# A change to a kernel

A Trainium2 kernel in raw Bass. Each change is traced through the code before it is run; then its result is given, and at the end why.

## The inputs

From the reference program:

~~~python
D_MODEL = 1024
BATCH = 1
SEQ = 256
DEPTH = 1
D_MIX = D_MODEL
D_CONV = D_MIX // 2
D_RET = D_MIX - D_CONV
N_RET_HEADS = 4
RET_HEAD_DIM = D_RET // N_RET_HEADS
CONV_WIDTH = 31
CHUNK = 128
D_FF = ((8 * D_MODEL // 3 + 255) // 256) * 256
D_PLE = 256
ROPE_BASE = 10000.0
EPS = 1e-6
D_IN = 2 * D_CONV + 4 * D_RET
DEPTH_2 = 2
GRID_W = 64
CTX_LEN = 256
N_MIXERS = 2
HEAD_DIM = 64
DA_HEADS = D_MODEL // (2 * HEAD_DIM)
NA_HEADS = D_MODEL // HEAD_DIM
NA_WIN_ROWS = 8
NA_WIN_COLS = 16
D_FF_2 = ((8 * D_MODEL + 3 * 256 - 1) // (3 * 256)) * 256
ROPE_THETA = 10000.0
Q_BLOCK = 128
_drawn_inputs = setup_inputs
def setup_inputs(seed=0):
    out = dict(first_inputs(seed))
    for name, value in second_inputs(seed + 1).items():
        if name != "x":
            out[name + "_2"] = value
    return out
def setup_inputs(seed=0):
    import zlib
    import numpy as np
    out = dict(_drawn_inputs(seed))
    spreads = {}
    factors = {'mix_pre_norm': 4.377,
     'conv_dw_b': 4.599,
     'conv_ln_w': 8.0,
     'conv_ln_b': 8.0,
     'mix_post_norm': 7.416,
     'ffn_pre_norm': 7.502,
     'ffn_post_norm': 8.0,
     'ple_post_norm': 8.0,
     'ada_b_2': 4.408,
     'norm_mix_2': 8.0,
     'norm_ffn_2': 5.067,
     'da_lambda_q1_2': 7.526,
     'da_lambda_k1_2': 8.0,
     'da_subln_2': 8.0,
     'na_rpb_2': 200.0,
     'norm_final_2': 23.274}
    for name, (base, spread) in spreads.items():
        noise = np.random.default_rng([zlib.crc32(name.encode()), seed]).standard_normal(out[name].shape)
        drawn = base * np.exp(spread * noise) if base else spread * noise
        out[name] = __import__('jax').numpy.asarray(drawn.astype(out[name].dtype))
    for name, factor in factors.items():
        out[name] = (out[name] * factor).astype(out[name].dtype)
    return out
~~~

## The kernel

This version passes the check below. Parts that the changes do not touch are left out, as marked.

~~~python
from contextlib import ExitStack
import numpy as np
import concourse.bass as bass
from concourse import mybir
F32 = mybir.dt.float32
F32R = mybir.dt.float32r
BF16 = mybir.dt.bfloat16
ALU = mybir.AluOpType
ACT = mybir.ActivationFunctionType
AX_X = mybir.AxisListType.X
P = 128
D = 1024
KT = D // P
SEQ = 256
NT = 2 * SEQ
# ... lines 16 to 19 left out
SLOTS = 4
# ... lines 21 to 24 left out
NA_H = 16
# ... lines 26 to 30 left out
class Phase:
    def __init__(self, name, step0, steps, pair0):
        self.name, self.step0, self.steps, self.pair0 = name, step0, steps, pair0
        self.per_pair = 3 if name.startswith("dn") else 1
        self.body = 1 if name == "pp" else 2 * self.per_pair
        self.iters = steps // self.body
        self.pairs = 0 if name == "pp" else steps // self.per_pair
def plan():
    out, step, pair = {}, 0, 0
    for name, steps in PHASES:
        out[name] = ph = Phase(name, step, steps, pair)
        step += steps
        pair += ph.pairs
    return out, step
PH, STEPS = plan()
UNITS = 2 * STEPS
PP0 = 2 * PH["pp"].step0
PP_ROW = 2 * PH["pg"].step0 - 2
PP_BANKS = (0, 1, 0, 7)
Q0, QP0 = 2 * PH["q0"].step0, PH["q0"].pair0
CHUNKS, CHUNK = 4, 6
WOVEN = CHUNK * (CHUNKS - 1)
ATT0 = 3 * DA_H
def chunk_unit(n):
    j, m, half = n // CHUNK, n % CHUNK // 2, n % 2
# ... lines 56 to 61 stand in the diff
NORMS = ["pre1", "c0", "post1", "fpre1", "fpost1", "ple1", "m0", "f0", "m1", "f1", "final"]
PCOLS = [("mix_pre", KT), ("mix_post", KT), ("ffn_pre", KT), ("ffn_post", KT), ("ple_post", KT), ("final", KT),
         ("n_mix", 2 * KT), ("n_ffn", 2 * KT), ("ada_b", 96), ("conv_w", CONV_T * CONV_W), ("conv_b", CONV_T),
         ("ln_w", CONV_T), ("ln_b", CONV_T), ("subln", 1), ("lam", 256)]
PAT = {}
_at = 0
# ... lines 68 to 82 left out
def section(l, part):
    return KT * ([0, 1, 4, 2, 3, 5][part] if l == 0 else part)
# ... lines 85 to 97 left out
def build(nc, wall, wada, cond, xin, pin, par, tab, tab_ret, tab_rope, tab_mask, rpb, out):
    with ExitStack() as ctx:
        sems = {}
        def S(name):
            if name not in sems:
                sems[name] = ctx.enter_context(nc.semaphore(name))
            return sems[name]
# ... lines 105 to 110 left out
        def at(name, shape, offset, dt=F32):
            size = 4 * int(np.prod(shape[1:]))
            assert offset + size <= base + arena_bytes, (name, offset + size - base - arena_bytes)
            return nc.alloc_sbuf_tensor_at(name, shape, dt, offset=offset)
# ... lines 115 to 118 left out
        class Region:
            def __init__(self, offset, size):
                self.o, self.end = offset, offset + size
            def take(self, name, shape, dt=F32):
                o = self.o
                self.o = (o + 4 * int(np.prod(shape[1:])) + 31) // 32 * 32
                assert self.o <= self.end, (name, self.o - self.end)
                return at(name, shape, o, dt)
        h = sb("h", [P, KT, NT])
        xs_at = cursor[0]
        xh = sb("xh", [P, KT, NT], F32R)
        xl = sb("xl", [P, KT, NT], F32R)
        y = sb("y", [P, KT, NT])
        y_at = cursor[0] - 4 * KT * NT
        raw = sb("raw", [P, SLOTS, HALF, 256])
        wh = sb("wh", [P, SLOTS, HALF, 256], F32R)
        wl = sb("wl", [P, SLOTS, HALF, 256], F32R)
# ... lines 136 to 140 left out
        mod = sb("mod", [P, 2, 48, 2])
        gsc = sb("gsc", [P, 2, 2, KT, 2])
        lam4 = sb("lam4", [P, 8])
        eps = sb("eps", [P, 1])
        idle = sb("idle", [P, 1])
        big_at = cursor[0]
        BIG = 4 * FT * NT * 2
        assert big_at + BIG <= base + arena_bytes, big_at + BIG - base - arena_bytes
# ... lines 149 to 154 stand in the diff
        sil = at("sil", [P, 2, NT], y_at)
        ft = at("ft", [P, 2, NT], y_at + 8 * NT)
        r = Region(big_at, BIG)
        u = r.take("u", [P, 16, SEQ])
        vb = r.take("vb", [P, 2, 512])
        up = r.take("up", [P, CONV_T, CONV_W - 1 + SEQ])
        cy = r.take("cy", [P, CONV_T, SEQ])
        sw = r.take("sw", [P, 8, SEQ])
        st = r.take("st", [P, RET_H, 384])
        on = r.take("on", [P, 2, RET_H, P])
        dt_ = r.take("dt_", [P, RET_H, 384])
        rcs = r.take("rcs", [P, 2, SEQ])
        ssq = r.take("ssq", [P, 8])
        csb = at("csb", [P, 2, D], big_at + BIG - 8 * D)
        ada = at("ada", [P, ADA_SLOTS, D], big_at + BIG - 8 * D - 4 * D * ADA_SLOTS)
        ada_late = at("ada_late", [P, 2, D], y_at + 8 * D)
        spare = (prm_at + 4 * PAT["lam"][0] + 31) // 32 * 32
        unread = nc.alloc_sbuf_tensor_at("unread", [P, D], BF16, offset=spare)
        assert r.o <= big_at + BIG - 8 * D - 4 * D * ADA_SLOTS and spare + 2 * D <= base + arena_bytes
        mix = at("mix", [P, KT, SEQ], y_at)
        r = Region(big_at + 8 * FT * SEQ, BIG - 8 * FT * SEQ - 4 * D * (ADA_SLOTS + 2))
        ptf = r.take("ptf", [P, 2, SEQ])
# ... lines 177 to 195 left out
        q1 = r.take("q1", [P, KT, SEQ])
        k1 = r.take("k1", [P, KT, NT])
        v1 = r.take("v1", [P, 4, D])
        bias = r.take("bias", [P, 2, NA_H, SEQ])
# ... lines 200 to 206 left out
        ps = ctx.enter_context(nc.psum_tensor("ps", [P, 8, 512], F32))
        landed = [S(f"landed{k}") for k in range(SLOTS)]
        hi_ready, lo_ready = S("hi_ready"), S("lo_ready")
# ... lines 210 to 212 left out
        bank_free = S("bank_free")
        def sums(name):
            return rstd_ps if name == "c0" else sums_ps
        def pair_banks(j, n, wide=False):
            if n == SEQ and wide:
                return ps[:, 2 * j:2 * j + 2, 0:SEQ]
            if n == SEQ:
                return ps[:, j, :].rearrange("p (a b) -> p a b", a=2)
            return ps[:, 2 * j:2 * j + 2, :]
        def tile_bank(j, o, n, wide=False):
# ... lines 223 to 227 left out
        rstd_ps, sums_ps, acc_ps = ps[:, 4, :], ps[:, 7, 0:NT // P], ps[:, 7, SEQ:NT]
# ... lines 229 to 233 left out
        def run(eng, ph, body, peel=0):
# ... lines 235 to 241 left out
        def pair_done(eng, ph, i, pair):
            eng.wait_ge(units_done, i * (2 * ph.body) + (2 * ph.step0 + 2 * ph.per_pair * (pair + 1) + SLOTS))
        def steps(eng, iters, per, depth, step):
# ... lines 245 to 260 left out
        class Link:
# ... lines 262 to 267 left out
            def steps(self, iters, per, depth, links, step):
# ... lines 269 to 280 left out
        def _(sp):
            def load(u_, slot, at_=None):
                sp.wait_ge(lo_ready, u_ + 1)
                sp.dma_start(raw[:, slot, :, :], wall[u_ if at_ is None else at_, :, :, :]).then_inc(landed[slot], 16)
            def swap_halves(j):
                sp.wait_ge(bank_free, QP0 + 3 * j + 2 + 2)
                for b in range(4):
                    src, dst = slice(32 * b, 32 * b + 32), slice(32 * (b ^ 1), 32 * (b ^ 1) + 32)
                    for m in range(2):
                        sp.dma_start(sww[dst, m, 2 * j:2 * j + 2, :], qk[src, m, 2 * j:2 * j + 2, 0:SEQ]).then_inc(S("swap_in"), 16)
            def load_ada(name, i, s, moved=0):
                per, slots, a0, _ = ADA_WOVEN[name]
                n = 2 * per
                if s < slots and last_tenant(name, s) is not None:
                    sp.wait_ge(ada_used, last_tenant(name, s) + 1 + ADA_SLOTS)
                sp.wait_ge(ada_used, i * n + (a0 + s + 1 + ADA_SLOTS - slots))
                if name == "gu0" and s == 0:
                    sp.wait_ge(S("xl_ready"), XL_COUNT["f0"])
                row = ada_row(i * n + a0 + s) if isinstance(i, int) else i * n + (a0 + s + moved)
                sp.dma_start(ada_slot(name, s % slots), wada[row, :, :]).then_inc(ada_landed[s % slots], 16)
            def load_bias(t, rr, kr):
                src = bass.AP(rpb.tensor, (kr + 7 - 2 * t - rr) * 31 + 15 - 63, [[1, 64], [15 * 31, NA_H], [1, 64]])
                sp.dma_start(bias[64 * rr:64 * rr + 64, t, :, 64 * kr:64 * kr + 64], src).then_inc(S("bias_in"), 16)
# ... lines 304 to 340 left out
            sp.dma_start(h[:, :, 0:SEQ], xin[:, :, 0:SEQ]).then_inc(S("x_in"), 16)
            sp.dma_start(csb[:], bass.AP(cond.tensor, 0, [[0, P], [D, 2], [1, D]])).then_inc(S("cond_in"), 16)
            for s in range(2):
                load(s, s)
            sp.dma_start(prm[:], par).then_inc(S("prm_in"), 16)
            sp.dma_start(ident[:], tab).then_inc(S("tab_in"), 16)
# ... lines 347 to 350 left out
            for u_ in range(2, 2 * PH["in_u"].steps):
                load(u_, u_ % SLOTS)
                if u_ >= 2:
                    load_ada("in_u", 0, u_ - 2)
            sp.dma_start(h[:, :, SEQ:NT], xin[:, :, SEQ:NT]).then_inc(S("ctx_in"), 16)
            at_ = 2 * PH["in_u"].steps
            for name in list(ADA_WOVEN)[1:]:
                if name == "gu0":
                    stream(at_, Q0)
                    for n in range(CHUNKS * CHUNK):
                        if n % CHUNK == 4 and n >= 10:
                            swap_halves((n - 10) // CHUNK)
                        load(Q0 + n, (Q0 + n) % SLOTS, chunk_unit(n))
                    at_ = Q0 + CHUNKS * CHUNK
                    for u_ in range(at_, at_ + 8):
                        if u_ == at_ + 4:
                            swap_halves(CHUNKS - 1)
                        load(u_, u_ % SLOTS)
                    at_ += 8
                if at_ < 2 * PH[name].step0:
                    stream(at_, 2 * PH[name].step0)
                at_ = 2 * (PH[name].step0 + PH[name].steps)
                stream(2 * PH[name].step0, at_, name)
            bias_unit = 2 * PH["q1"].step0 + SLOTS
            stream(at_, bias_unit)
# ... lines 376 to 381 stand in the diff
            stream(bias_unit + 16, UNITS)
            for k in range(0, KT, 4):
                sp.wait_ge(S("final_ready"), k + 4)
                sp.dma_start(out[:, k:k + 4, :], y[:, k:k + 4, 0:SEQ]).then_inc(S("stored"), 16)
            sp.wait_ge(S("stored"), 32)
        @block.gpsimd
        def _(pool):
            def low(u_, slot):
                pool.wait_ge(hi_ready, u_ + 1)
                nc.gpsimd.tensor_tensor(wl[:, slot, :, :], raw[:, slot, :, :], wh[:, slot, :, :].bitcast(F32),
                                        ALU.subtract).then_inc(lo_ready, 1)
            pool.sem_inc(lo_ready, SLOTS)
            nc.gpsimd.memset(eps[:], EPS).then_inc(S("consts"), 1)
            nc.gpsimd.memset(ones[:], 1.0).then_inc(S("consts"), 1)
            def lows(u0, u1):
                with pool.Fori(0, (u1 - u0) // SLOTS) as i:
                    for s in range(SLOTS):
                        low(i * SLOTS + (u0 + s), (u0 + s) % SLOTS)
                for u_ in range(u0 + (u1 - u0) // SLOTS * SLOTS, u1):
                    low(u_, u_ % SLOTS)
            ends = [Q0 + CHUNK, 2 * PH["wo1"].step0]
            first = 2 * PH["out"].step0
# ... lines 404 to 406 left out
            for part, tiles in enumerate((slice(0, 4), slice(4, 6))):
# ... lines 408 to 413 left out
                nc.gpsimd.tensor_tensor(at_u, at_u, sw[:, tiles, :], ALU.add).then_inc(S("ret_roped"), 1)
            def input_lows(src, xh0):
                for k in range(KT):
                    pool.wait_ge(S("xh_ready"), xh0 + k + 1)
                    nc.gpsimd.tensor_tensor(xl[:, k, 0:SEQ], src[:, k, 0:SEQ], xh[:, k, 0:SEQ].bitcast(F32), ALU.subtract)\
                        .then_inc(S("xl_ready"), 1)
# ... lines 420 to 425 left out
            def rotate(head):
                hh, hd = head % 2, head
                pool.wait_ge(bank_free, QP0 + 3 * (head // 2) + 2 + 2)
# ... lines 429 to 445 left out
                nc.gpsimd.tensor_tensor(qkl[:, hh, :, 0:SEQ], qkr[:, hh, :, 0:SEQ], qkh[:, hh, :, 0:SEQ].bitcast(F32),
                                        ALU.subtract).then_inc(S("qkr_ready"), 1)
            pool.wait_ge(S("rope_in"), 16)
            for j in range(CHUNKS):
                for head in (2 * j, 2 * j + 1):
                    u_ = Q0 + CHUNK * (j + 1) + head % 2
# ... lines 452 to 457 left out
            pool.wait_ge(bank_free, PH["v1"].pair0 + 2)
# ... lines 459 to 472 left out
        def _(act):
            def high(u_, n, slot):
                act.wait_ge(landed[slot], n * 16)
                act.wait_ge(units_done, u_ + 1)
                nc.scalar.activation(wh[:, slot, :, :], raw[:, slot, :, :], ACT.Copy).then_inc(hi_ready, 1)
            def high_step(ph, i, j):
                for half in range(2):
                    c = 2 * (ph.step0 + j + 1) + half
                    if isinstance(i, int) and c + 2 * ph.body * i >= UNITS:
                        return
                    high(i * (2 * ph.body) + c, i * (2 * ph.body // SLOTS) + (c // SLOTS + 1), c % SLOTS)
            def second_step(ph):
                for half in range(2):
                    u_ = 2 * (ph.step0 + 1) + half
# ... lines 487 to 498 left out
            def root(name, n, t0=0):
                act.wait_ge(S("sum_ready"), NORMS.index(name) + 1)
                nc.scalar.activation(rcol[:, t0 // P:n // P], sums(name)[:, t0 // P:n // P], ACT.Sqrt, scale=1.0 / D,
                                     bias=eps[:, 0:1]).then_inc(S("root_ready"), 1)
            def square_pair(ph, name, n, p, src=None):
# ... lines 504 to 510 left out
                elif n == NT and p == 3:
                    for o in range(2):
                        if o == 0:
                            act.wait_ge(S("tile_ready"), 1 + (name == "m1"))
                        else:
                            act.wait_ge(bank_free, ph.pair0 + p + 3)
                        nc.scalar.activation(new[:, o, :], src[:, 2 * p + o, 0:n], ACT.Square).then_inc(S("sq_new"), 1)
                    return
                else:
                    act.wait_ge(bank_free, ph.pair0 + p + 3)
                    src = src[:, 2 * p:2 * p + 2, 0:n]
                nc.scalar.activation(new, src, ACT.Square).then_inc(S("sq_new"), 2)
            def stream_summed(ph, name, n, src=None):
# ... lines 524 to 536 left out
                for u_ in ahead[1:]:
                    high(u_, u_ // SLOTS + 1, u_ % SLOTS)
            def norm(name, src, n, h_count=None, t0=0):
                preload(ACT.Sqrt)
                for k in range(KT):
                    if h_count is not None:
# ... lines 543 to 545 left out
            def split(sem, count0, src, n, scale=None, between=None):
                for k in range(KT):
                    if between and k in between:
                        between[k](k // 2)
                    act.wait_ge(S(sem), count0 + k + 1)
                    nc.scalar.activation(xh[:, k, 0:n], src[:, k, 0:n], ACT.Copy,
                                         scale=1.0 if scale is None else scale[:, k:k + 1]).then_inc(S("xh_ready"), 1)
            def split_shifted(count0, l, shift, n):
                for k in range(KT):
                    act.wait_ge(S("xr_ready"), count0 + k + 1)
                    for c in range(n // SEQ):
# ... lines 557 to 562 stand in the diff
                nc.scalar.activation(sq[:, k, 0:SEQ], h[:, k, 0:SEQ], ACT.Square).then_inc(S("sq_ready"), 1)
            act.wait_ge(S("cond_in"), 16)
            nc.scalar.activation(csb[:], csb[:], ACT.Silu).then_inc(S("cond_ready"), 1)
            act.wait_ge(S("consts"), 2)
            preload(ACT.Sqrt)
            root("pre1", SEQ)
            for u_ in range(2):
                high(u_, 1, u_)
            split("xr_ready", 0, y, SEQ, par_ap("mix_pre"))
# ... lines 572 to 577 left out
            def take(ph, i, j, dst, src, func):
                pair_done(act, ph, i, j)
                act.wait_ge(bank_free, i * 2 + (ph.pair0 + j + 2))
                settled(act)
                nc.scalar.activation(dst, src, func).then_inc(bank_free, 1)
            for j in range(2):
                high_step(PH["in_u"], 0, j)
# ... lines 585 to 589 left out
            def take_qkg(i):
                gate = isinstance(i, int)
                if gate:
                    act.wait_ge(bank_free, PH["in_f"].pair0 + 4 + 2)
# ... lines 594 to 619 left out
            nc.scalar.activation(ssq[:], ssq[:], ACT.Sqrt, scale=1.0 / P, bias=eps[:, 0:1]).then_inc(S("ret_root"), 1)
# ... lines 621 to 625 left out
            for c in range(CONV_T):
                nc.scalar.activation(mix[:, c, :], cy[:, c, :], ACT.Silu, scale=par_ap("ln_w", c, 1),
                                     bias=par_ap("ln_b", c, 1)).then_inc(S("mix_conv"), 1)
                act.wait_ge(S("mix_conv"), c + 1)
                nc.scalar.activation(xh[:, c, 0:SEQ], mix[:, c, :], ACT.Copy).then_inc(S("xh_ready"), 1)
            act.wait_ge(S("mix_ret"), 1)
            for c in range(CONV_T, KT):
                nc.scalar.activation(xh[:, c, 0:SEQ], mix[:, c, :], ACT.Copy).then_inc(S("xh_ready"), 1)
# ... lines 634 to 637 left out
            def take_pp(pair):
                if pair < 3:
                    act.wait_ge(S("pp_ready"), pair + 1)
                else:
                    act.wait_ge(units_done, PP0 + 2 + SLOTS)
# ... lines 643 to 650 left out
            def gate_up(ph, n, f0):
                def body(i, ahead=0):
                    for j in range(2):
# ... lines 654 to 658 left out
                        act.wait_ge(bank_free, i * 2 + (ph.pair0 + j + 3))
# ... lines 660 to 669 left out
            stream_summed(PH["dn"], "fpost1", SEQ)
            second_step(PH["pg"])
            split("h_ready", KT, h, SEQ)
            ph = PH["pg"]
            preload(ACT.Sigmoid)
            for p in range(4):
                if p:
                    high_step(ph, 0, p)
# ... lines 678 to 683 stand in the diff
            act.dma_start(rope[:], tab_rope).then_inc(S("rope_in"), 16)
# ... lines 685 to 697 stand in the diff
                    def exps(w):
                        q, k3, r6, b = w % 2, w % 3, w % 6, 4 - 4 * set_of(w)
                        act.wait_ge(S("s_max"), w + 1)
                        if w >= 2:
                            act.wait_ge(S("pt_psum"), w - 1)
                        for m in range(2):
                            for t in range(1 if k3 < 2 else 2):
                                c = slice(0, 512) if k3 < 2 else slice(t * 256, t * 256 + 256)
                                nc.scalar.activation(e2[:, q, m, c], ps[:, b + m, c], ACT.Exp, scale=0.125,
                                                     bias=sm[:, r6, 2 * t + m:2 * t + m + 1],
# ... lines 708 to 724 left out
                    for w in range(WOVEN):
# ... lines 726 to 730 left out
                        u_ = Q0 + CHUNK + 2 + w
# ... lines 732 to 744 left out
                    nc.scalar.activation(ort[:], ort[:], ACT.Sqrt, scale=1.0 / P, bias=eps[:, 0:1]).then_inc(S("da_root"), 1)
                    for t in range(4):
                        for b in range(2):
                            act.wait_ge(S("o_t"), 2 * t + b + 1)
                            nc.scalar.activation(xh[:, 4 * b:4 * b + 4, t * P:t * P + P],
                                                 ps[:, b + 2 * (t % 2), :].rearrange("p (a b) -> p a b", a=4), ACT.Copy,
                                                 scale=par_ap("subln")).then_inc(S("oh_ready"), 1)
                else:
# ... lines 753 to 758 left out
                    def step(i, w):
# ... lines 760 to 764 left out
                        if live(i, w, KT // 2, 4):
# ... lines 766 to 768 left out
                            for m in range(2):
                                nc.scalar.activation(e1[:, q, m, :], ps[:, 2 * q + m, :], ACT.Exp, bias=sm1[:, w, 2 + m:3 + m],
                                                     accum_out=sm1[:, w, 4 + m:5 + m]).then_inc(S("ne_ready"), 1)
                    steps(act, KT // 2, 4, 2, step)
                    for t in range(2):
                        for b in range(2):
                            act.wait_ge(S("no_t"), 2 * t + b + 1)
                            nc.scalar.activation(xh[:, 4 * b:4 * b + 4, t * P:t * P + P].rearrange("p a (r c) -> p a r c", c=64),
                                                 ps[:, b + 2 * t, :].rearrange("p (a r c) -> p a r c", a=4, c=64)[:, :, :, ::-1],
                                                 ACT.Copy)\
# ... lines 779 to 785 stand in the diff
                stream_summed(PH[f"dn{l}"], ("m1", "final")[l], n, h)
        @block.tensor
        def _(pe):
            def unit_ready(ph, i, j, half):
                c = 2 * (ph.step0 + j) + half
                pe.wait_ge(lo_ready, i * (2 * ph.body) + (c + 1 + SLOTS))
                return c % SLOTS
            def banks_ready(ph, i, pair):
                pe.wait_ge(bank_free, i * 2 + (ph.pair0 + pair + 1))
# ... lines 795 to 798 left out
            def features(ph, n, a=xh, b=xl, ktiles=KT, fresh=None, wide=False):
                def body(i):
                    for j in range(ph.body):
                        pair = j // ph.per_pair
                        if j % ph.per_pair == 0:
                            banks_ready(ph, i, pair)
                        for half in range(2):
                            slot = unit_ready(ph, i, j, half)
                            k0 = 2 * HALF * (j % ph.per_pair) + HALF * half
                            for o in range(2):
                                c = slice(o * P, o * P + P)
                                for kk in range(min(HALF, ktiles - k0)):
                                    k = k0 + kk
                                    if fresh and o == 0 and pair == 0:
                                        sem, n0, each = fresh
                                        pe.wait_ge(S(sem), n0 + each * (k + 1))
                                    mm = three(tile_bank(pair, o, n, wide), wh[:, slot, kk, c], wl[:, slot, kk, c],
                                               a[:, k, 0:n], b[:, k, 0:n], k == 0 and (n == NT or wide or o == 0), k == ktiles - 1)
                            mm.then_inc(units_done, 1)
                run(pe, ph, body)
# ... lines 819 to 842 left out
            def norm_sum(name, n, t0=0, waiting=(0, 0, 0)):
# ... lines 844 to 852 left out
                if name in SUMMED:
                    s_ = list(SUMMED).index(name)
                    new, acc = square_sums(name, n)
                    pe.wait_ge(S("acc_ready"), 3 * s_ + 3)
                    pe.wait_ge(bank_free, PH[SUMMED[name]].pair0 + 5)
# ... lines 858 to 862 left out
                else:
                    tiles = sum(KT for other in NORMS[:m] if other not in SUMMED)
                    for k in range(KT):
                        pe.wait_ge(S("sq_ready"), tiles + k + 1)
                        mm = column(sq[:, k, :], k == 0, k == KT - 1)
                        if k < KT - 1:
                            keep_busy(waiting[0], 0)
                mm.then_inc(S("sum_ready"), 1)
                if name in SPREAD:
                    keep_busy(waiting[1], 0)
# ... lines 873 to 879 stand in the diff
            pe.sem_inc(units_done, SLOTS)
            for name, n in (("ns_ready", 4),
                            ("npt_psum", 4), ("npv_done", 2)):
                pe.sem_inc(S(name), n)
            pe.wait_ge(S("consts"), 2)
            keep_busy(34, 0)
            norm_sum("pre1", SEQ, waiting=(0, 3, 14))
            features(PH["in_u"], SEQ, fresh=("xl_ready", 0, 1))
            features(PH["in_f"], SEQ)
            tokens(PH["in_v"], 2)
            norm_sum("c0", NT, SEQ)
            pe.wait_ge(bank_free, PH["out"].pair0 + 2)
# ... lines 892 to 949 left out
            features(PH["gu"], SEQ, fresh=("xl_ready", 2 * KT, 1))
            features(PH["dn"], SEQ, fh[SEQ], fl[SEQ], FT, fresh=("f_lo", 2, 1))
            norm_sum("fpost1", SEQ, waiting=(8, 3, 24))
            features(PH["pg"], SEQ, fresh=("xl_ready", 3 * KT, 1))
            norm_sum("ple1", SEQ, waiting=(12, 3, 14))
            for l in range(2):
# ... lines 956 to 962 stand in the diff
                        pair, m, half = n // 2, n % CHUNK // 2, n % 2
                        slot, b = (Q0 + n) % SLOTS, 2 * (pair % 2)
                        if part == 0:
                            if half == 0:
                                pe.wait_ge(bank_free, QP0 + pair + 1)
                            pe.wait_ge(lo_ready, Q0 + n + 1 + SLOTS)
                        if m < 2:
                            c = slice(part * P, part * P + P)
# ... lines 971 to 977 stand in the diff
                            for t in range(2 * part, 2 * part + 2):
                                o = ps[:, b + part, (t % 2) * 256:(t % 2) * 256 + 256]
                                for kk in range(HALF):
                                    k = HALF * half + kk
                                    xa, xb = xh[:, k, t * P:t * P + P], xl[:, k, t * P:t * P + P]
# ... lines 983 to 989 left out
                    def reuse(w, sem, each):
                        if w == WOVEN + 1:
                            pe.wait_ge(bank_free, PH["wo0"].pair0 + 2)
# ... lines 993 to 1015 left out
                    def values(w):
                        q, head, k3, b = w % 2, w // 3, w % 3, 7 - 4 * set_of(w)
                        reuse(w, "o_taken", 1)
                        pe.wait_ge(bank_free, QP0 + 3 * (head // 2) + 3 + 2)
# ... lines 1020 to 1057 left out
                else:
# ... lines 1059 to 1085 left out
                    def first_scores():
                        pe.wait_ge(bank_free, PH["wo1"].pair0 + 1)
                        nscores(0, 0)
                    def step(i, w):
                        first = isinstance(i, int) and i == 0
                        if first and w == 1:
                            nturn(0, 0)
                            pe.wait_ge(bank_free, PH["wo1"].pair0 + 2)
# ... lines 1094 to 1118 left out
        def _(dve):
# ... lines 1120 to 1129 left out
            V.tensor_reduce(lam4[:, 0:2], y[:, 0:2, 0:64], AX_X, ALU.add).then_inc(S("lam_dot"), 1)
            xh_count = [0]
# ... lines 1132 to 1142 left out
            def scale_in(src, n, gain):
                def scaled(k):
                    V.tensor_tensor(y[:, k, 0:n], src[:, k, 0:n], rstd_ps[:, 0:n], ALU.mult).then_inc(S("xr_ready"), 1)
                def low(k):
                    xh_count[0] += 1
                    dve.wait_ge(S("xh_ready"), xh_count[0])
                    V.scalar_tensor_tensor(xl[:, k, 0:n], y[:, k, 0:n], gain[:, k:k + 1], xh[:, k, 0:n].bitcast(F32),
                                           ALU.mult, ALU.subtract).then_inc(S("xl_ready"), 1)
                lagged(scaled, low, 2)
            def modulate(l, w, n):
                parts = [slice(c * SEQ, c * SEQ + SEQ) for c in range(n // SEQ)]
                def scaled(k):
                    for c, t in enumerate(parts):
                        ins = V.scalar_tensor_tensor(y[:, k, t], h[:, k, t], gsc[:, l, w, k, c:c + 1], rstd_ps[:, t],
                                                     ALU.mult, ALU.mult)
                    ins.then_inc(S("xr_ready"), 1)
                def low(k):
                    for c, t in enumerate(parts):
                        xh_count[0] += 1
                        dve.wait_ge(S("xh_ready"), xh_count[0])
# ... lines 1163 to 1168 stand in the diff
                    return
                per, slots, a0, _ = ADA_WOVEN[ph.name]
                late = ph.name in ("gu0", "dn0")
                dve.wait_ge(S("cond_psum"), 6 if late else 2 if ph.name == "in_u" else 4)
                both = csb_late if late else csb_ps
                for s in range(per * j, per * j + per):
                    dve.wait_ge(ada_landed[s % slots],
                                i * (16 * 2 * per // slots) + 16 * (slot_tenants(ph.name, s % slots) + s // slots + 1))
                    at_ = bass.ds(i * (2 * per) + (a0 + s), 1)
# ... lines 1178 to 1186 left out
            def modulation(l, parts):
                last_row = l * ADA_UNITS + max(section(l, part) for part in parts) + KT
# ... lines 1189 to 1195 left out
                for w, name in enumerate(("n_mix", "n_ffn")):
                    if 1 + 3 * w in parts:
                        o = section(l, 1 + 3 * w)
                        V.scalar_tensor_tensor(gsc[:, l, w, :, :], mod[:, l, o:o + KT, :], 1.0,
                                               par_ap(name, l * KT, KT).unsqueeze(2).to_broadcast([P, KT, 2]),
                                               ALU.add, ALU.mult).then_inc(S("gsc_ready"), 1)
                dve.wait_ge(S("gsc_ready"), 2 * (l + 1))
            def low_tile(src, n, k):
                xh_count[0] += 1
                dve.wait_ge(S("xh_ready"), xh_count[0])
                V.tensor_tensor(xl[:, k, 0:n], src[:, k, 0:n], xh[:, k, 0:n].bitcast(F32), ALU.subtract)\
                    .then_inc(S("xl_ready"), 1)
# ... lines 1208 to 1210 left out
            def add_normed(src, gain):
# ... lines 1212 to 1214 left out
                def add(k):
                    post[0] += 1
                    dve.wait_ge(S("post_scaled"), post[0])
                    V.tensor_tensor(h[:, k, 0:SEQ], h[:, k, 0:SEQ], src[:, k, 0:SEQ], ALU.add).then_inc(S("h_ready"), 1)
                lagged(scaled, add, 1)
            def add_squares(name, n, p):
                new, acc = square_sums(name, n)
                dve.wait_ge(S("sq_new"), 8 * list(SUMMED).index(name) + 2 * p + 2)
                if n == NT:
                    if p:
                        link(V.tensor_tensor(acc, acc, new[:, 0, :], ALU.add))
                        V.tensor_tensor(acc, acc, new[:, 1, :], ALU.add).then_inc(S("acc_ready"), 1)
                        dve.wait_ge(S("acc_ready"), 3 * list(SUMMED).index(name) + p + 1)
                    else:
                        V.tensor_tensor(acc, new[:, 0, :], new[:, 1, :], ALU.add).then_inc(S("acc_ready"), 1)
                        dve.wait_ge(S("acc_ready"), 3 * list(SUMMED).index(name) + 1)
                    return
                if p:
                    link(V.tensor_tensor(acc_ps, new[:, 0, :], acc_ps, ALU.add))
                else:
                    link(V.tensor_copy(acc_ps, new[:, 0, :]))
                if p < 2:
                    V.tensor_tensor(acc_ps, new[:, 1, :], acc_ps, ALU.add).then_inc(S("acc_ready"), 1)
                else:
# ... lines 1239 to 1253 stand in the diff
                    condition(ph, p // 2, p % 2)
                    if p:
                        add_squares(norm, SEQ, p - 1)
                    dve.wait_ge(S("sq_new"), 8 * list(SUMMED).index(norm) + 2 * p + 2)
                    V.tensor_scalar(dst[:, 2 * p:2 * p + 2, 0:SEQ], pair_banks(p % 2, SEQ), 1.0, None, ALU.mult)\
                        .then_inc(bank_free, 1)
            def take_tokens(ph, tiles, dst, within=None):
                def body(i):
                    for j in range(2):
# ... lines 1263 to 1265 left out
                        pair_done(dve, ph, i, j)
                        V.tensor_scalar(dst[:, :, bass.ds(i * 512 + 256 * j, 256)],
                                        ps[:, 2 * j:2 * j + tiles // 2, :].rearrange("p a (b c) -> p (a b) c", b=2),
                                        1.0, None, ALU.mult).then_inc(bank_free, 1)
                run(dve, ph, body, ph.iters - 1 if within else 0)
            def take_gated(ph, n, l, w, norm):
                for p in range(4):
# ... lines 1273 to 1285 left out
                    ins.then_inc(bank_free, 1)
            def gate_up(ph, n, f0):
                def body(i):
                    for j in range(2):
# ... lines 1290 to 1292 left out
                        V.tensor_tensor(ft[:, j, 0:n], sil[:, j, 0:n], tile_bank(j, 1, n), ALU.mult).then_inc(bank_free, 1)
                        dve.wait_ge(S("f_hi"), i * 2 + (f0 + j + 1))
                        f1 = bass.ds(i * 2 + j, 1)
                        V.tensor_tensor(fl[n][:, f1, :].rearrange("p a b -> p (a b)"), ft[:, j, 0:n],
                                        fh[n][:, f1, :].rearrange("p a b -> p (a b)").bitcast(F32),
                                        ALU.subtract).then_inc(S("f_lo"), 1)
# ... lines 1299 to 1304 left out
            for j in range(2):
                pair_done(dve, ph, 1, j)
                dve.wait_ge(bank_free, ph.pair0 + 4 + j)
                V.tensor_tensor(up[:, 2 * j:2 * j + 2, CONV_W - 1:], pair_banks(j, SEQ), u[:, 2 * j:2 * j + 2, :],
                                ALU.mult).then_inc(bank_free, 1)
            dve.wait_ge(bank_free, ph.pair0 + 4 + 2)
            for c in range(CONV_T):
                V.tensor_scalar(conv_ps[:, c, :], up[:, c, 0:SEQ], par_ap("conv_w", c * CONV_W, 1), par_ap("conv_b", c, 1),
                                ALU.mult, ALU.add).then_inc(S("conv_tap"), 1)
            cw0 = PAT["conv_w"][0]
            with dve.Fori(1, CONV_W - 1) as i:
                for c in range(CONV_T):
                    dve.wait_ge(S("conv_tap"), i * CONV_T + (c - CONV_T + 1))
                    V.scalar_tensor_tensor(conv_ps[:, c, :], up[:, c, bass.ds(i, SEQ)], prm[:, bass.ds(i + (cw0 + c * CONV_W), 1)],
                                           conv_ps[:, c, :], ALU.mult, ALU.add).then_inc(S("conv_tap"), 1)
            last = CONV_W - 1
            for c in range(CONV_T):
                dve.wait_ge(S("conv_tap"), last * CONV_T + (c - CONV_T + 1))
                V.scalar_tensor_tensor(cy[:, c, :], up[:, c, last:last + SEQ], par_ap("conv_w", c * CONV_W + last, 1),
                                       conv_ps[:, c, :], ALU.mult, ALU.add).then_inc(S("conv_tap"), 1)
# ... lines 1325 to 1329 left out
            V.tensor_tensor(u[:, 10:12, :], u[:, 10:12, :], sw[:, 6:8, :], ALU.add).then_inc(S("ret_k_roped"), 1)
# ... lines 1331 to 1338 left out
            V.tensor_reduce(ssq[:], on[:].rearrange("p a b c -> p (a b) c"), AX_X, ALU.add).then_inc(S("ret_ssq"), 1)
# ... lines 1340 to 1358 left out
            V.tensor_tensor(ptl[:], ptf[:], pth[:].bitcast(F32), ALU.subtract).then_inc(S("p_lo"), 1)
# ... lines 1360 to 1363 left out
            for k in range(KT):
                V.scalar_tensor_tensor(y[:, k, 0:SEQ], h[:, k, 0:SEQ], par_ap("ffn_pre", k, 1), rstd_ps[:, 0:SEQ],
                                       ALU.mult, ALU.mult).then_inc(S("xr_ready"), 1)
            xh_count[0] += KT
            gate_up(PH["gu"], SEQ, 0)
            take_summed(PH["dn"], y, "fpost1")
            recip("fpost1", SEQ)
            add_normed(y, par_ap("ffn_post"))
            xh_count[0] += KT
            dve.wait_ge(S("pp_taken"), 4)
            modulation(0, (0, 1, 3, 4, 2))
            for p in range(4):
                if p:
                    add_squares("ple1", SEQ, p - 1)
# ... lines 1378 to 1383 stand in the diff
                n = NT if l == 0 else SEQ
# ... lines 1385 to 1391 stand in the diff
                        dve.wait_ge(units_done, Q0 + 2 * pair + 2 + SLOTS)
                        src = ps[:, b:b + 2, :]
                        if m < 2:
                            V.tensor_scalar(qk[:, m, 2 * j:2 * j + 2, :], src, 1.0, None, ALU.mult).then_inc(bank_free, 1)
                        else:
                            V.tensor_scalar(vv[:, :, 256 * j:256 * j + 256], src.rearrange("p a (b c) -> p (a b) c", b=2),
                                            1.0, None, ALU.mult).then_inc(bank_free, 1)
# ... lines 1399 to 1411 left out
                    def combine(w):
                        q, k3, r6 = w % 2, w % 3, w % 6
                        dve.wait_ge(S("e_ready"), 4 * (w + 1))
                        tiles = 1 if k3 < 2 else 2
# ... lines 1416 to 1460 left out
                    for t in range(4):
                        for b in range(2):
                            dve.wait_ge(S("oh_ready"), 2 * t + b + 1)
                            x_ = (slice(None), slice(4 * b, 4 * b + 4), slice(t * P, t * P + P))
                            V.scalar_tensor_tensor(xl[x_], ps[:, b + 2 * (t % 2), :].rearrange("p (a b) -> p a b", a=4),
# ... lines 1466 to 1472 stand in the diff
                    for t in range(2):
                        V.tensor_tensor(bias[:, t, :, :], bias[:, t, :, :], mask[:].unsqueeze(1).to_broadcast([P, NA_H, SEQ]),
                                        ALU.add).then_inc(S("masked"), 1)
                    def nmax(i, w):
                        q, t, r4 = w % 2, w % 2, w
                        dve.wait_ge(S("ns_ready"), i * 4 + (w + 5))
                        heads = bass.ds(i * 4 + 2 * (w // 2), 2)
                        pair = ps[:, 2 * q:2 * q + 2, :]
                        link(V.tensor_tensor(pair[:, :, 0:SEQ], pair[:, :, 0:SEQ], bias[:, t, heads, :], ALU.add))
                        link(V.tensor_reduce(sm1[:, r4, 0:2], pair, AX_X, ALU.max))
                        V.tensor_scalar(sm1[:, r4, 2:4], sm1[:, r4, 0:2], -1.0, None, ALU.mult).then_inc(S("ns_max"), 1)
                    def ntake(i, w):
# ... lines 1485 to 1487 left out
                        V.tensor_tensor(o1[:, t, bass.ds(i * 256 + (w // 2) * P, P)].rearrange("p (m c) -> p m c", m=2),
# ... lines 1489 to 1500 left out
                    for t in range(2):
                        for b in range(2):
                            dve.wait_ge(S("oh_ready"), 8 + 2 * t + b + 1)
                            x_ = (slice(None), slice(4 * b, 4 * b + 4), slice(t * P, t * P + P))
                            V.tensor_tensor(xl[x_].rearrange("p a (r c) -> p a r c", c=64),
                                            ps[:, b + 2 * t, :].rearrange("p (a r c) -> p a r c", a=4, c=64)[:, :, :, ::-1],
                                            xh[x_].bitcast(F32).rearrange("p a (r c) -> p a r c", c=64), ALU.subtract).then_inc(S("nol_ready"), 1)
# ... lines 1508 to 1608 left out
~~~

## The check

Each version is built for the chip and then run in the instruction-level simulator with its race detector on. The run must end, and the outputs must be finite and agree with the reference within bounds. A version can fail by a data race, a semaphore race, a deadlock, NaN or inf, wrong values, a read of memory that it has not written, or a refusal by the build. The simulator fills memory that was never written with NaN and refuses most reads of bytes that still belong to an earlier tile. The race detector takes semaphore waits and drains, with what follows from them, as order. Queue order serves between TensorE's matmuls and transposes, except in the row-tile case below; on another engine it does not order a compute instruction's write after an earlier compute instruction's read, whatever the distance. It also counts as data races, when nothing orders them, two engines on one PSUM bank and 32-partition quadrant, reads included; two matmuls from different row tiles of one tiling mode into one bank and quadrant; and two Pool instructions in which different Q7 cores both read or both write the same 16 partitions, the cores being counted from each operand's start partition. A wait on an engine's compute instruction covers its earlier compute instructions. Most reads of SBUF or PSUM bytes last written under another tensor's name are refused, padding included.

## Change 1, to the kernel above

~~~diff
--- before.py
+++ after.py
@@ -56,6 +56,7 @@
     return Q0 + 8 * m + 2 * j + half
 def set_of(w):
     return 1 if w >= WOVEN and w % 2 else 0
+CTX_TILES = (range(0, 3), range(3, 6), range(6, KT))
 XL_COUNT = {"m0": 6 * KT, "f0": 8 * KT, "m1": 10 * KT, "f1": 11 * KT}
 SPREAD = ["pre1", "post1", "fpre1", "fpost1", "ple1", "m0", "f0", "m1", "f1", "final"]
 SUMMED = {"post1": "out", "fpost1": "dn", "ple1": "pg", "f0": "wo0", "m1": "dn0", "f1": "wo1", "final": "dn1"}
@@ -149,6 +150,7 @@
         prm_at = (big_at + BIG + 31) // 32 * 32
         prm = at("prm", [P, NPAR], prm_at)
         sq = at("sq", [P, KT, NT], xs_at)
+        yc = at("yc", [P, KT, SEQ], big_at)
         fh = {SEQ: at("fh1", [P, FT, SEQ], big_at, F32R), NT: at("fh2", [P, FT, NT], big_at, F32R)}
         fl = {SEQ: at("fl1", [P, FT, SEQ], big_at + 4 * FT * SEQ, F32R),
               NT: at("fl2", [P, FT, NT], big_at + 4 * FT * NT, F32R)}
@@ -376,6 +378,8 @@
             for n in range(16):
                 load(bias_unit + n, (bias_unit + n) % SLOTS)
                 if n == 0:
+                    sp.wait_ge(S("xl_ready"), XL_COUNT["m1"] - KT)
+                if n == 3:
                     sp.wait_ge(S("xl_ready"), XL_COUNT["m1"])
                     sp.dma_start(mask[:], tab_mask).then_inc(S("mask_in"), 16)
                 load_bias(n // 8, n // 4 % 2, n % 4)
@@ -557,6 +561,11 @@
                         t = slice(c * SEQ, c * SEQ + SEQ)
                         nc.scalar.activation(xh[:, k, t], y[:, k, t], ACT.Identity,
                                              bias=mod[:, l, section(l, shift) + k, c:c + 1]).then_inc(S("xh_ready"), 1)
+            def split_part(count0, l, c, tiles, src):
+                for k in tiles:
+                    act.wait_ge(S("xr_ready"), count0 + k + 1)
+                    nc.scalar.activation(xh[:, k, c * SEQ:c * SEQ + SEQ], src[:, k, :], ACT.Identity,
+                                         bias=mod[:, l, section(l, 0) + k, c:c + 1]).then_inc(S("xh_ready"), 1)
             act.sem_inc(S("ne_ready"), 4)
             act.wait_ge(S("x_in"), 16)
             for k in range(KT):
@@ -678,6 +687,8 @@
                     square_pair(ph, "ple1", SEQ, p - 1, ppo)
                 pair_done(act, ph, 0, p)
                 nc.scalar.activation(pair_banks(p % 2, SEQ), pair_banks(p % 2, SEQ), ACT.Sigmoid).then_inc(S("sigm_ready"), 1)
+                if p < 3:
+                    split_part(2 * KT, 0, 1, CTX_TILES[p], yc)
             square_pair(ph, "ple1", SEQ, 3, ppo)
             preload(ACT.Sqrt)
             root("ple1", SEQ)
@@ -685,13 +696,21 @@
             for l in range(2):
                 if l == 0:
                     norm("m0", h, SEQ, 2 * KT)
-                split_shifted((2 + 2 * l) * KT, l, 0, NT)
+                split_part((3 + 2 * l) * KT, l, 0, range(KT), y[:, :, 0:SEQ])
                 if l == 0:
                     preload(ACT.Exp)
                     for u_ in range(Q0 + 2, Q0 + CHUNK + 2):
                         high(u_, u_ // SLOTS + 1, u_ % SLOTS)
                 else:
-                    for name in ("q1", "k1", "v1"):
+                    high_step(PH["q1"], 0, 0)
+                    for k in range(KT):
+                        split_part(6 * KT, 1, 1, (k,), y[:, :, SEQ:NT])
+                        if k in (2, 5):
+                            u_ = 2 * PH["q1"].step0 + 4 + k // 3
+                            high(u_, u_ // SLOTS + 1, u_ % SLOTS)
+                    for j in range(2, PH["q1"].steps):
+                        high_step(PH["q1"], 0, j)
+                    for name in ("k1", "v1"):
                         stream_only(PH[name])
                     preload(ACT.Exp)
                 if l == 0:
@@ -779,7 +798,7 @@
                                 .then_inc(S("oh_ready"), 1)
                 n = NT if l == 0 else SEQ
                 stream_summed(PH[f"wo{l}"], f"f{l}", n, h)
-                split_shifted((3 + 2 * l) * KT, l, 3, n)
+                split_shifted((4 + 3 * l) * KT, l, 3, n)
                 if l == 0:
                     condition_to(csb_late)
                 gate_up(PH[f"gu{l}"], n, FT * (l + 1))
@@ -873,7 +892,7 @@
                     if m == 0:
                         pe.wait_ge(S("tab_in"), 16)
                     pe.wait_ge(S("rcol_ready"), m + 1)
-                    for t in range(4 if name == "m0" else n // P):
+                    for t in range(4 if name == "fpost1" else n // P):
                         mm = nc.tensor.transpose(rstd_ps[:, t * P:t * P + P], rcol[:, t:t + 1].to_broadcast([P, P]), ident[:])
                     mm.then_inc(S("rstd_ready"), 1)
                     keep_busy(waiting[2], 0)
@@ -956,7 +975,8 @@
                 n = NT if l == 0 else SEQ
                 norm_sum(f"m{l}", NT if l else SEQ, waiting=(6 if l else 1, 3, 26))
                 if l == 1:
-                    features(PH["q1"], n, fresh=("xl_ready", XL_COUNT["m1"] - 2 * KT, 2), wide=True)
+                    features(PH["q1"], n, fresh=("xl_ready", XL_COUNT["m1"] - 2 * KT, 1), wide=True)
+                    pe.wait_ge(S("xl_ready"), XL_COUNT["m1"])
                     features(PH["k1"], NT)
                 if l == 0:
                     def project(n, part):
@@ -971,7 +991,7 @@
                             for kk in range(HALF):
                                 k = HALF * half + kk
                                 if part == 0 and pair == 0:
-                                    pe.wait_ge(S("xl_ready"), XL_COUNT["m0"] - 2 * KT + 2 * (k + 1))
+                                    pe.wait_ge(S("xl_ready"), XL_COUNT["m0"] - KT + k + 1)
                                 mm = three(ps[:, b + part, :], wh[:, slot, kk, c], wl[:, slot, kk, c], xh[:, k, :], xl[:, k, :],
                                            k == 0, k == KT - 1)
                         else:
@@ -1163,6 +1183,20 @@
                         V.scalar_tensor_tensor(xl[:, k, t], y[:, k, t], mod[:, l, section(l, 3 * w) + k, c:c + 1],
                                                xh[:, k, t].bitcast(F32), ALU.add, ALU.subtract).then_inc(S("xl_ready"), 1)
                 lagged(scaled, low, 2)
+            def modulate_part(l, c, tiles, lows, to):
+                t = slice(c * SEQ, c * SEQ + SEQ)
+                tiles, lows = list(tiles), list(lows)
+                for n_ in range(max(len(tiles), len(lows))):
+                    for k in tiles[n_:n_ + 1]:
+                        V.scalar_tensor_tensor(to[:, k, :], h[:, k, t], gsc[:, l, 0, k, c:c + 1], rstd_ps[:, t],
+                                               ALU.mult, ALU.mult).then_inc(S("xr_ready"), 1)
+                    for k in lows[n_:n_ + 1]:
+                        if k is None:
+                            continue
+                        xh_count[0] += 1
+                        dve.wait_ge(S("xh_ready"), xh_count[0])
+                        V.scalar_tensor_tensor(xl[:, k, t], to[:, k, :], mod[:, l, section(l, 0) + k, c:c + 1],
+                                               xh[:, k, t].bitcast(F32), ALU.add, ALU.subtract).then_inc(S("xl_ready"), 1)
             mod_flat = mod[:].rearrange("p l t c -> p (l t) c")
             def condition(ph, i, j):
                 if ph.name not in ADA_WOVEN:
@@ -1239,15 +1273,12 @@
                     V.tensor_tensor(acc, new[:, 1, :], acc_ps, ALU.add).then_inc(S("acc_ready"), 1)
                 dve.wait_ge(S("acc_ready"), 3 * list(SUMMED).index(name) + p + 1)
             post = [0]
-            def take(ph, n, dst, falling=False, scale=1.0, wide=False):
+            def take(ph, n, dst):
                 def body(i):
                     for j in range(2):
                         pair_done(dve, ph, i, j)
-                        src, to = pair_banks(j, n, wide), dst[:, bass.ds(i * 4 + 2 * j, 2), 0:n]
-                        if falling:
-                            src = src.rearrange("p a (r c) -> p a r c", c=64)[:, :, :, ::-1]
-                            to = to.rearrange("p a (r c) -> p a r c", c=64)
-                        V.tensor_scalar(to, src, scale, None, ALU.mult).then_inc(bank_free, 1)
+                        V.tensor_scalar(dst[:, bass.ds(i * 4 + 2 * j, 2), 0:n], pair_banks(j, n), 1.0, None, ALU.mult)\
+                            .then_inc(bank_free, 1)
                 run(dve, ph, body)
             def take_summed(ph, dst, norm):
                 for p in range(4):
@@ -1378,6 +1409,7 @@
                 dve.wait_ge(S("sigm_ready"), p + 1)
                 V.tensor_tensor(ppo[:, 2 * p:2 * p + 2, :], ppo[:, 2 * p:2 * p + 2, :], pair_banks(p % 2, SEQ), ALU.mult)\
                     .then_inc(bank_free, 1)
+                modulate_part(0, 1, CTX_TILES[p] if p < 3 else (), CTX_TILES[p - 1] if p else (), yc)
             recip("ple1", SEQ)
             add_normed(ppo, par_ap("ple_post"))
             for l in range(2):
@@ -1385,7 +1417,7 @@
                 if l:
                     modulation(1, range(6))
                 recip(f"m{l}", NT if l else SEQ)
-                modulate(l, 0, NT)
+                modulate_part(l, 0, range(KT), [None, None] + list(range(KT)), y[:, :, 0:SEQ])
                 if l == 0:
                     def take_pair(pair):
                         j, m, b = pair // 3, pair % 3, 2 * (pair % 2)
@@ -1466,7 +1498,16 @@
                                                    par_ap("subln"), xh[x_].bitcast(F32), ALU.mult, ALU.subtract)\
                                 .then_inc(S("ol_ready"), 1)
                 else:
-                    take(PH["q1"], SEQ, q1, falling=True, scale=0.125, wide=True)
+                    def take_query(p):
+                        pair_done(dve, PH["q1"], 0, p)
+                        src = pair_banks(p % 2, SEQ, True).rearrange("p a (r c) -> p a r c", c=64)[:, :, :, ::-1]
+                        to = q1[:, 2 * p:2 * p + 2, :].rearrange("p a (r c) -> p a r c", c=64)
+                        V.tensor_scalar(to, src, 0.125, None, ALU.mult).then_inc(bank_free, 1)
+                    modulate_part(1, 1, range(0, 5), [None, None] + list(range(0, 3)), y[:, :, SEQ:NT])
+                    take_query(0)
+                    modulate_part(1, 1, range(5, KT), range(3, KT), y[:, :, SEQ:NT])
+                    for p in range(1, 4):
+                        take_query(p)
                     take(PH["k1"], NT, k1)
                     dve.wait_ge(S("bias_in"), 16 * 16)
                     dve.wait_ge(S("mask_in"), 16)
~~~

### Trace

1. Hunks in order.
- `CTX_TILES`: tiles 0-2, 3-5, 6-7.
- `yc`: [P, 8, 256] at `big_at`, 8192 bytes.
- SP: waits `xl_ready` at `XL_COUNT["m1"] - KT` at n 0 and at the full count at n 3, before `mask`.
- ACT: `split_part`, called in the pg loop, at m0 and at m1; q1 highs are interleaved with it. The f split base becomes (4+3l)*KT.
- PE: four transposes at fpost1 instead of m0; q1 fresh step 1, plus a wait before k1; project waits at `XL_COUNT["m0"] - KT + k + 1`.
- DVE: `modulate_part`, simpler `take`, context parts in pg, `take_query` for q1.

2. `yc` bytes. `fh1` starts at `big_at` with FT = 22 tiles of 1024 bytes; `ptf`'s region starts at 8*22*256 = 45056. `yc` covers 0..8191, so it overlies only `fh1` in that layout. Is `fh1` still read? DVE writes `yc` after `sigm_ready` p+1, which follows ACT's `pair_done` for pg pair 0. PE runs dn before pg, so the `fh1` reads are finished. Every `yc[:, k, :]` is written before ACT and DVE read it under that name.

3. `rstd_ps` context columns. Do they hold the context rstd during pg? `rcol[:, 2:4]` comes from the c0 norm (`norm_sum("c0", NT, SEQ)`). The printed `root` writes only t0//P to n//P, so SEQ norms leave columns 2:4 alone. The fpost1 transposes fill 0..511 of bank 4 before `rstd_ready`, which precedes the DVE work of `add_normed`. The ple1 and m0 transposes write columns 0..255 only; a transpose clears bits, not data, as the Trainium skill's PSUM page has it for `first_mm`.

4. Bank 4 collisions. pg pairs use banks 0 and 1, sums and `acc_ps` use bank 7. DVE reads bank 4 at p = 0..2; the next transposes wait for `rcol_ready` after DVE's ple1 recip. At m1, q1 wide uses banks 0..3 and k1 banks 0..3 while DVE reads bank 4. No overlap in the printed lines.

5. `xr_ready` counts. pre1 gives 8 and fpre1 16. The pg context split waits 17..24 (base 2*KT) and m0 25..32 (base 3*KT). f0's base 4*KT = 32 gives 33..40. m1 part 0 has base 5*KT = 40, part 1 base 6*KT = 48, f1 base 7*KT = 56. The emitting order on DVE is the same, so all agree.

6. `xh_ready` order. ACT: pg split, context tiles 0..7, m0 tiles 0..7. DVE adds KT for the pg split, then runs lows at p = 1 (0-2), p = 2 (3-5), p = 3 (6, 7), then m0. At l = 1 both run part 0, then part 1. Pool's input lows for pg use earlier counts.

7. `xl_ready`. pg waits 25..32 in pair 0; the DVE context lows start at p = 1, after `sigm_ready` 2, so they cannot meet those waits early. They bring 32 to 40; project waits 48-8+k+1 = 41..48. f0 reaches 64; q1 waits 65..72 and k1 waits 80. Context halves are thus complete before `xh[:, k, :]` is read in project.

8. pg loop progress. ACT at p = 0: sigmoid, then waits for xr 17, which DVE emits after its multiply of pair 0, which needs only that sigmoid. At p = 1 ACT squares pair 0, does sigmoid 1 and splits tiles 3-5; DVE adds squares 0, multiplies, modulates 3-5 and lows 0-2, already split. At p = 3 there are no tiles, only lows 6 and 7. No cycle.

9. Does `norm("m0")` destroy the context? `sq` overlies `xh` exactly, 16384 bytes. The printed square form writes `sq[:, k, 0:SEQ]`, and the call passes n = SEQ, so bytes of columns 256..511 stay `xh`'s. The location of `square_sums` for ple1 is left out; no printed line puts it in the context columns.

10. q1 interlock, q = first unit of q1. ACT: highs q+2, q+3; splits 0-2; high q+4; splits 3-5; high q+5; splits 6, 7; then j = 2, 3 give q+6..q+9. High q+4 needs unit q done and load q+4, issued at n 0 before SP's wait. DVE before it does tiles 0-4 and lows 0-2, which need only splits 0-2. `take_query(0)` needs unit q+1, whose inputs are part 0 and low q+1. Then tiles 5-7 let split 5 go, and lows 3-7 run.

11. SP side: n 0 waits for 72, part 0 only. Loads q+5 and q+6 follow. Load q+7 needs low q+3, from high q+3, issued early. Then SP waits for 80, which needs only splits up to 7, before high q+6 on ACT. Units q+8 onward come after. PE's pair 2 needs `take_query(0)`'s increment, already done. No deadlock.

12. Do early bias loads hit live bytes? They used to wait for 80, now 72 for n 0..2. Part 0 lows at 72 imply dn0 has ended; `bias` is in a region whose base is left out. Sizes q1 8, k1 16, v1 16, bias 32 KiB fit the 88 KiB big area, apart from `y`. `mask` keeps the full count.

13. `take_query` operands: banks 2(p%2), +1, reversed 64-column rows, scale 0.125, same destination tiles 2p, 2p+1; the PSUM read with an SBUF write is legal. `pair_done` gives 2*step0+2(p+1)+4, matching one step per pair.

14. WAR on `yc`. ACT's reads are covered by `xh_ready`, DVE's by `xl_ready`, then PE units, then `take_pair`. The rope DMA leaves after `root("ple1")`, which does not cover lows 6 and 7. Would rope lie in bytes 6144..8191 of the big area? Its address is left out, and no printed line places it there.

15. Weighing: counts, interlocks and banks agree. The riskiest new access is the early `xh`/`xl` context write and its survival to project; it closes by `norm("m0", h, SEQ, ...)` writing 0:SEQ only and the wait at 41..48. Residual risk sits in the unseen addresses of rope and the square sums. The forecast is a pass.

Verdict before the run: it passes the check (chance of passing: 76 in 100).

### Result

The version passed the check.

## Why change 1 passed

A near version failed with a data race:

~~~text
RaceCondition: Single-core race (core 0)
READ(fh2_69) without proper synchronization with prior op WRITE(bias_108) that updates bias_in to 16, but this READ only waited on bias_in >= 0. The prior op is SDMA packets on HWDGE queue of SP (qSPDynamicHW) engines 0,1,2,3,4,5,6,7,8,9,10,11,12,13,14,15 (#350 on engine 0).
Prior Instruction I-849 :  SP DMACopy out=[dt.float32@bias_108_set:[[8192, 64], [256, 16], [1, 64]]] in=[dt.float32@rpb_set+169:[[1, 64], [465, 16], [1, 64]]] queue=qSPDynamicHW mode=Copy oob_is_err=True cce_op=AluOpType.bypass single_packet=False ant_dge_precooked=False  update:S[bias_in]+=16
[cut]
~~~

From that version to this one:

~~~diff
--- before.py
+++ after.py
@@ -378,5 +378,7 @@
             for n in range(16):
                 load(bias_unit + n, (bias_unit + n) % SLOTS)
-                if n == 1:
+                if n == 0:
+                    sp.wait_ge(S("xl_ready"), XL_COUNT["m1"] - KT)
+                if n == 3:
                     sp.wait_ge(S("xl_ready"), XL_COUNT["m1"])
                     sp.dma_start(mask[:], tab_mask).then_inc(S("mask_in"), 16)
~~~

The easiest place to break is the first bias transfer. `bias` shares bytes with `fh2`, the `dn0` operand, as the message shows. In the near version, n = 0 issued `load_bias(0, 0, 0)` with no `xl_ready` wait; the first one stood at n = 1. The message's source offset 169 is 7*31 + 15 - 63, which four of the sixteen transfers share; `bias_in` going to 16 and the output starting at offset 0 single out the first.

Its only recent wait was the weight load's `sp.wait_ge(lo_ready, u_ + 1)`. With q the first q1 unit, `bias_unit` is q+4, so this covers Pool's low for unit q. That low needs `hi_ready`, and ACT's high waits only for unit q-4. The three units q-3 to q-1, likely the last of `dn0`, could still read `fh2`. The message does not name the reader.

Here `sp.wait_ge(S("xl_ready"), XL_COUNT["m1"] - KT)` waits for 72 before that DMA. Counts 65 to 72 come from `modulate_part(1, 0, ...)`, after `recip("m1", ...)`, which depends on PE's m1 norm. PE issues that after `dn0`, so the `fh2` reads are over. The full 80 at n = 3 still guards `mask`, while loads q+4 to q+7 are issued first. The rule is the race detector's: a DMA's write over bytes that TensorE has read needs a wait that follows the earlier read. Harm on a chip was not run.

The trace in hindsight. The forecast was right. Step 12 decided the real risk: 72 "imply dn0 has ended". It did not spell out the chain through the m1 norm, and the last step named the early context write as riskiest instead. Step 9 leaned on the left-out bodies of `norm` and `square_sums`, step 12 on the unseen base of `bias`, and step 14 on rope's unseen address. The pass settles these for the simulator; the near message also shows that `bias` does overlap `fh2`, which step 12 left open.

To carry over. When a wait before a DMA into reused bytes is moved or lowered, check the first DMA of the loop: the count it waits for must come after the last read of the old tensor, since a weight-slot wait runs units behind.
